# A change to a kernel

A Trainium2 kernel in raw Bass. Each change is traced through the code before it is run; then its result is given, and at the end why.

## The inputs

From the reference program:

~~~python
D_MODEL = 1024
BATCH = 1
SEQ = 128
DEPTH = 2
DEC_BATCH = 1
DEC_SEQ = 256
PAST_LEN = 128
GRID_W = 64
N_EVEN = (DEPTH + 1) // 2
N_ODD = DEPTH // 2
H_RET = 4
RET_DK = 128
RET_DV = 128
RET_W = H_RET * RET_DV
RET_CHUNK = 128
H_DIFF = 4
DIFF_QK = 64
DIFF_V = 128
DIFF_W = H_DIFF * DIFF_V
Q_BLOCK = 128
ROPE_BASE = 10000.0
HY_BANDS = 16
HY_EMB = 1 + 2 * HY_BANDS
HY_FH = 64
HY_DECAY_TARGET = 1e-2
HY_FAST = 0.3
HY_SLOW = 1.5
HY_SHIFT = 0.05
N_EXPERTS = 16
N_GROUPS = 4
TOP_K = 2
D_FF_EXPERT = 512
ALPHA = (2 * DEPTH) ** 0.25
BETA = (8 * DEPTH) ** -0.25
LN_EPS = 1e-5
kernel_name = 'hybrid_retention_diffattn_hyena_moe_diffusion_step'
~~~

The reference program's inputs, by name, type and shape:

~~~text
x_prompt: float32 [1, 128, 1024]
x_sample: float32 [1, 256, 1024]
cache_diff_k: float32 [1, 1, 128, 4, 128]
cache_diff_v: float32 [1, 1, 128, 4, 128]
state_ret_fwd: float32 [1, 1, 4, 128, 128]
state_ret_bwd: float32 [1, 1, 4, 128, 128]
c: float32 [1, 1024]
c_ctx: float32 [1024]
ada_w: float32 [2, 1024, 6144]
ada_b: float32 [2, 6144]
ln_w: float32 [2, 2, 1024]
ln_b: float32 [2, 2, 1024]
ev_w_in: float32 [1, 1024, 3584]
ev_w_out: float32 [1, 1024, 1024]
ret_decay_fwd: float32 [1, 4]
ret_decay_bwd: float32 [1, 4]
ret_gn_w: float32 [1, 512]
diff_lambda: float32 [1, 4, 64]
diff_subln_w: float32 [1, 128]
hy_w_in: float32 [1, 1024, 3072]
hy_conv_w: float32 [1, 3, 3072]
hy_conv_b: float32 [1, 3072]
hy_ffn_w1: float32 [1, 33, 64]
hy_ffn_b1: float32 [1, 64]
hy_ffn_w2: float32 [1, 64, 64]
hy_ffn_b2: float32 [1, 64]
hy_ffn_w3: float32 [1, 64, 2048]
hy_freq: float32 [1, 64]
hy_filter_bias: float32 [1, 1024]
hy_w_out: float32 [1, 1024, 1024]
router_w: float32 [1024, 16]
router_bias: float32 [16]
moe_w_gate: float32 [2, 16, 1024, 512]
moe_w_up: float32 [2, 16, 1024, 512]
moe_w_down: float32 [2, 16, 512, 1024]
~~~

## The kernel

This version passes the check below. Parts that the changes do not touch are left out, as marked.

~~~python
import math
from contextlib import ExitStack
import concourse.bass as bass
from concourse import mybir
import numpy as np
F32 = mybir.dt.float32
I32 = mybir.dt.int32
ACT = mybir.ActivationFunctionType
ALU = mybir.AluOpType
AX = mybir.AxisListType.X
P = 128
D = 1024
KT = D // P
NT = 3
T = NT * P
CTX = P
H = 4
EV_CHUNKS = 7
NE = 16
NG = 4
FT = 4
BLK = 64
HALF = 256
MAX_BLOCKS = NE + 2 * T // BLK
HY_T = 24
FH = 64
EMB = 33
ALPHA = 4 ** 0.25
EPS = 1e-5
LAM_INIT = 0.8 - 0.6 * math.exp(0.0)
QK_SCALE = 64 ** -0.5
BIG = 1e30
ROUND = 1.5 * 2.0 ** 23
TWO_PI_HI = 6.28125
TWO_PI_LO = 2 * math.pi - 6.28125
RING = 6
CHUNK = 4096
STAGING = RING - 1
ADA_ORDER = [(0, 0), (0, 1), (0, 3), (0, 2), (0, 4), (0, 5), (1, 0), (1, 1), (1, 2), (1, 3), (1, 4), (1, 5)]
COLUMN_PAIRS = [p for p in ADA_ORDER if p[1] not in (2, 5)]
GATE_PAIRS = [p for p in ADA_ORDER if p[1] in (2, 5)]
def pair_chunks(layer, q):
    return [("ada", layer, 2 * q), ("ada", layer, 2 * q + 1)]
def matrix_chunks(name, first, last):
    return [(name, 0, c) for c in range(first, last)]
BEFORE = (pair_chunks(0, 0) + pair_chunks(0, 1) + matrix_chunks("ev_in", 0, 3) + pair_chunks(0, 3) + matrix_chunks("ev_in", 3, 7)
          + pair_chunks(0, 2) + pair_chunks(0, 4) + matrix_chunks("ev_out", 0, 2) + pair_chunks(0, 5))
BETWEEN = (pair_chunks(1, 0) + pair_chunks(1, 1) + pair_chunks(1, 2) + pair_chunks(1, 3) + matrix_chunks("hy_in", 0, 6)
# ... lines 49 to 52 left out
CHUNKS = MOE1 + 3 * NE
def ring_slots():
    slots = [i % STAGING for i in range(len(BEFORE))] + [i % RING for i in range(3 * NE)]
    slots += [i % STAGING for i in range(len(BETWEEN))] + [i % RING for i in range(3 * NE)]
    seen = [0] * RING
    held, full, before = [None] * RING, [], []
    for n, slot in enumerate(slots):
        seen[slot] += 1
        full.append(16 * seen[slot])
        before.append(held[slot])
        held[slot] = n
    return slots, full, before
SLOT, FULL, PREVIOUS = ring_slots()
K_ID, K_TRI, K_ONE, K_KEYG, K_KEYE, K_WF, K_LEFT, K_J = 0, 128, 256, 384, 388, 404, 407, 408
K_N = 409
M_RELF, M_RELB, M_MF, M_MB, M_XI, M_XB, M_RC, M_RS, M_DC, M_DS = (
    0, 128, 256, 384, 512, 640, 768, 1024, 1280, 1408)
M_N = 1536
DFT_N = 1280
def constants():
# ... lines 73 to 94 left out
    for tile in range(2):
        t = np.arange(tile * P, tile * P + P)
        for width, c0, s0 in ((128, M_RC, M_RS), (64, M_DC, M_DS)):
            quarter = width // 4
            inv = (10000.0 ** (-np.arange(quarter, dtype=np.float32) / quarter)).astype(np.float32)
            for a, pos in enumerate((t // 64, t % 64)):
                ang = (pos[:, None].astype(np.float32) * inv[None, :]).astype(np.float64)
                for two in range(2):
# ... lines 103 to 106 left out
    for n, base, tiles in ((n_ctx, 0, 1), (n_smp, 256, 2)):
        for k, trig in enumerate((np.cos, np.sin)):
            for tile in range(tiles):
                width = tiles * P
# ... lines 111 to 125 left out
def trunk_program(nc, a, out):
    ctx = ExitStack()
    with ctx:
        def sb(name, shape, dt=F32):
            return ctx.enter_context(nc.sbuf_tensor(name, shape, dt))
        def sem(name):
            return ctx.enter_context(nc.semaphore(name))
        ring = sb("ring", [P, RING, CHUNK])
        x = sb("x", [P, NT, D])
        hT = sb("hT", [P, KT, T])
        arena = sb("arena", [P, 19456])
        keep = sb("keep", [P, K_N])
        small = sb("small", [P, 1664])
        idx = sb("idx", [P, 2 * NT], I32)
        table = sb("table", [1, NE + 1], I32)
        ada_bias = sb("ada_bias", [P, 512])
        bank = [ctx.enter_context(nc.psum_tensor(f"bank{i}", [P, 512], F32))[:, :] for i in range(8)]
        slots = nc.dram_tensor("slot_rows", [(MAX_BLOCKS + 2) * BLK, D], F32).ap()
        gates = nc.dram_tensor("gate_rows", [2, 2, 2, D], F32).ap()
        def at(off, *dims, rows=P, src=arena):
            n = math.prod(dims)
            v = src[0:rows, off:off + n]
            if len(dims) == 2:
                return v.rearrange("p (a b) -> p a b", b=dims[1])
            if len(dims) == 3:
                return v.rearrange("p (a b c) -> p a b c", b=dims[1], c=dims[2])
            return v
        top = [0]
        def tiny(*dims, rows=P):
            off = top[0]
            top[0] += math.prod(dims)
            return at(off, *dims, rows=rows, src=small)
        ident = keep[:, K_ID:K_ID + P]
        tri = keep[:, K_TRI:K_TRI + P]
        ones = keep[:, K_ONE:K_ONE + P]
        xf = x[:, :, :].rearrange("p t d -> p (t d)")
        hf = hT[:, :, :].rearrange("p k t -> p (k t)")
        router_w = tiny(KT, NE)
        router_b = tiny(NE)
        condT = tiny(KT * 2 + 64)
        modT = tiny(48, 2)
        gn_w = tiny(512)
        lam_in = tiny(4, 64)
        subln = tiny(P)
        decay = tiny(2 * H)
        lg = tiny(2 * H)
        lgt = tiny(4, 2 * H)
        g_chunk = tiny(2 * H)
        zeta = tiny(2, H)
        lam = tiny(4)
        stats = tiny(NT, 12)
        mv = tiny(NT, 2)
        sd = tiny(NT)
        rstd = tiny(NT)
        nmr = tiny(NT)
        hy_cols = tiny(104)
        ffn_cols = tiny(3, rows=FH)
        mod_rows = [ring[:, STAGING, q * 512:(q + 1) * 512] for q in range(6)]
        cond_rows = at(18432, P, rows=16)
        hy_rows = at(18560, P, rows=104)
        proj = at(0, NT, EV_CHUNKS, 512)
        QR, KR, VR, GR, QD, KD, VD = range(EV_CHUNKS)
        mixc = at(12288, M_N)
        qdT = at(10752, H, T)
        kdT = at(12288, H, T)
        ckT = at(13824, H, P)
        cv = at(14336, H, P)
        decay_T = at(14848, H, P)
        xi_f = at(15360, H, P)
        xi_b = at(15872, H, P)
        s0 = at(16384, 2, H, P)
        s1 = at(17408, 2, H, P)
        s_out = at(18432, 2, H, P)
        zeros = at(18432, D, rows=BLK)
        decay_bwd = s1[:, 0]
        qrT = at(0, H, T, src=hf)
        krT = at(1536, H, T, src=hf)
        rope_tmp = at(0, 512, src=xf)
        qxi = at(0, 4, H, P, src=xf)
        kz23 = at(2048, 2, 512, src=xf)
        ck_raw = at(2560, 512, src=xf)
        probs = at(0, 2, 2, 384, src=xf)
        adiff = at(1536, 2, 384, src=xf)
        adT = at(2304, 2, 384, src=xf)
        h_tok = at(0, NT, D)
        slot_in = at(3072, 512)
        slot_inT = at(4096, FT, 2, BLK)
        gu_rows = at(4608, 512)
        silu_g = at(5120, FT, BLK)
        act_T = at(5632, FT, BLK)
        slot_out = at(7168, 512)
        picked = at(8192, NT, 2, D)
        x0T = at(0, KT, T)
        ufT = at(3072, KT, T)
# ... lines 220 to 233 left out
        LN_AT = [(0, 4096), (14336, None), (6144, 10240), (14336, None)]
        R0 = 9000
        def rt(k, *dims):
            return at(R0 + 48 * k, *dims)
# ... lines 238 to 261 left out
        cond_act, condT_mm, condT_rdy = sem("cond_act"), sem("condT_mm"), sem("condT_ready")
        ada_mm, mod_row, modT_mm, modT_rdy = sem("ada_mm"), sem("mod_row"), sem("modT_mm"), sem("modT_ready")
        gate_out = [sem(f"gate_out{n}") for n in range(4)]
        xT_mm, hT_act, hT_dve = sem("xT_mm"), sem("hT_act"), sem("hT_dve")
        lg_rdy, tab_act, tab_dve = sem("lg_ready"), sem("tab_act"), sem("tab_dve")
# ... lines 267 to 282 left out
        MS = [{n: sem(f"{n}_{layer}") for n in (
            "row_in", "rowT_mm", "rowT", "gu_mm", "gu_out", "guT_mm", "silu", "act", "down_mm", "slot_evac",
            "slot_stored")} for layer in range(2)]
        fmm, farg, fsin = sem("filter_mm"), sem("filter_arg"), sem("filter_sin")
        hyc_mm, hyc = sem("hycols_mm"), sem("hycols")
# ... lines 288 to 299 left out
        OUT_DMAS = 4
        def cols(w, c):
            return w[:, c * 512:(c + 1) * 512].rearrange("(k p) n -> p k n", p=P)
        def chunk_of(n):
            return BEFORE[n] if n < MOE0 else BETWEEN[n - HYBRID1]
        def chunk_at(*what):
            return BEFORE.index(what) if what in BEFORE else HYBRID1 + BETWEEN.index(what)
        def chunk_src(n):
            name, layer, c = chunk_of(n)
            return cols(a[{"ada": "ada_w", "ev_in": "ev_w_in", "ev_out": "ev_w_out", "hy_in": "hy_w_in", "hy_out": "hy_w_out"}[name]][layer], c)
        def used(n):
            name, layer, c = chunk_of(n)
            if name == "ada":
                return ada_mm, ADA_ORDER.index((layer, c // 2)) + 1
            if name == "ev_in":
                return proj_mm, NT * (c + 1)
            if name == "hy_in":
                return hy_mm, 4 * (c + 1)
            return mix_mm[0 if name == "ev_out" else 1], NT * (c + 1)
        def full(n):
            return ring_full[SLOT[n]], FULL[n]
        def slot8(n):
            return ring[:, SLOT[n], :].rearrange("p (k n) -> p k n", k=KT)
        def slot4(n):
            return ring[:, SLOT[n], :].rearrange("p (k n) -> p k n", k=FT)
        def expert_matrix(sp, layer, e, s, j):
            src = a[("moe_w_gate", "moe_w_up", "moe_w_down")[j]][layer].rearrange("e d f -> (e d) f")
            rows = D if j < 2 else 512
            src = src[bass.ds(e * rows, rows), :].rearrange("(k p) n -> p k n", p=P)
            dst = slot8(s + j) if j < 2 else slot4(s + j)
            sp.dma_start(dst, src).then_inc(ring_full[SLOT[s + j]], 16)
        block = ctx.enter_context(nc.Block())
        def counter(eng, name, value):
            reg = eng.alloc_register(name)
            eng.reg_mov(reg, value)
            return reg
        def wait_counted(eng, semaphore, reg, step):
            eng.wait_ge(semaphore, reg)
            eng.reg_add(reg, reg, step)
        def ln_rows(pool, n):
            off = LN_AT[n][0]
            l, s = n // 2, n % 2
            g = at(off, 2, D)
            pool.wait_ge(gate_out[n], 32)
            for group in range(2):
                pool.dma_start(g[:, group, :], gates[l, s, group:group + 1, :].to_broadcast([P, D])).then_inc(lnrow_in, 16)
            pool.dma_start(at(off + 2 * D, D), a["ln_w"][l, s:s + 1, :].to_broadcast([P, D])).then_inc(lnrow_in, 16)
            pool.dma_start(at(off + 3 * D, D), a["ln_b"][l, s:s + 1, :].to_broadcast([P, D])).then_inc(lnrow_in, 16)
        def ln_sum(n, t):
            r = LN_AT[n][1]
            return picked[:, t, 0, :] if r is None else at(r + t * D, D)
        def pool_ln(pool, n):
            b = at(LN_AT[n][0] + 3 * D, D)
            pool.wait_ge(ln_w, n + 1)
            pool.tensor_tensor(x[:, 0, :], ln_sum(n, 0), b, ALU.add).then_inc(x_rdy, 1)
        def pool_gates(pool, n):
            l, q = GATE_PAIRS[n]
            pool.wait_ge(mod_row, ADA_ORDER.index((l, q)) + 1)
            for odd in range(2):
                pool.dma_start(gates[l, n % 2, :, odd * 512:odd * 512 + 512],
                               mod_rows[q][odd * 64:odd * 64 + 2, :]).then_inc(gate_out[n], 16)
        def pool_moe(pool, l):
            S = MS[l]
            pool.wait_ge(idx_rdy, 2 * (l + 1))
            pool.wait_ge(htok_act, 6 * (l + 1))
            if l == 0:
                pool.wait_ge(zeroed, 16 * ZERO_DMAS)
            for r in range(2):
                for t in range(NT):
                    pool.indirect_dma_start(slots[:, :], bass.IndirectOffsetOnAxis(ap=idx[:, r * NT + t:r * NT + t + 1], axis=0),
                                            h_tok[:, t, :], None).then_inc(scattered, 16)
            pool.wait_ge(table_rdy, l + 1)
            blocks = pool.value_load(table[0:1, NE:NE + 1], min_val=NE, max_val=MAX_BLOCKS)
            pool.wait_ge(scattered, 16 * 6 * (l + 1))
            def row_halves(block):
                for half in range(2):
                    pool.dma_start(slot_in[half * BLK:(half + 1) * BLK, :],
                                   slots[bass.ds(block * BLK, BLK), half * 512:half * 512 + 512]).then_inc(S["row_in"], 16)
            row_halves(0)
            if l == 1:
                pool_gates(pool, 3)
                ln_rows(pool, 3)
            with pool.Fori(1, blocks + 1) as b:
                pool.wait_ge(S["rowT_mm"], b)
                row_halves(b)
            pool.wait_ge(S["row_in"], blocks * 32 + 32)
            pool.wait_ge(S["slot_stored"], blocks * 32 + 32)
            pool.wait_ge(S["rowT"], blocks + 1)
            pool.tensor_tensor(idle, wsel[:, 0, 0:1], wsel[:, 0, 0:1], ALU.add).then_inc(idle_set, 1)
            pool.wait_ge(idle_set, l + 1)
            for t in range(NT):
                for r in range(2):
                    pool.indirect_dma_start(picked[:, t, r, :], None, slots[:, :],
                                            bass.IndirectOffsetOnAxis(ap=idx[:, r * NT + t:r * NT + t + 1], axis=0)).then_inc(gathered[t], 16)
        def hy_half_loads(pool, half):
            for k in range(2):
                pool.dma_start(w3[half][:, k, :], a["hy_ffn_w3"][0][:, k * D + half * 512:k * D + half * 512 + 512]).then_inc(taps_in[half], 16)
            pool.dma_start(win[half], a["c_win"][:, half * 512:half * 512 + 512].rearrange("(t p) n -> p t n", p=P)).then_inc(taps_in[half], 16)
        ROPED = (QR, KR, QD, KD)
        def act_proj_count(c):
            return sum(1 if k in ROPED else NT for k in range(c + 1))
        def dve_proj_count(c):
            return sum(2 if k in ROPED else 0 for k in range(c + 1))
        def act_ada(act, l, q, b):
            act.wait_ge(ada_mm, ADA_ORDER.index((l, q)) + 1)
            act.activation(mod_rows[q], b, ACT.Copy).then_inc(mod_row, 1)
        def pe_condition(pe):
            pe.wait_ge(cond_act, 1)
            pe.transpose(bank[7][:, 0:16], cond_rows, ident[0:16, 0:16]).then_inc(condT_mm, 1)
            pe.wait_ge(condT_rdy, 1)
        def pe_ada(pe, l, q, b):
            chunks = [chunk_at("ada", l, 2 * q + odd) for odd in range(2)]
            for n in chunks:
                pe.wait_ge(*full(n))
            for k in range(KT):
                for odd, n in enumerate(chunks):
                    pe.matmul(b[64 * odd:64 * odd + 64, :], condT[:, 2 * k:2 * k + 64], slot8(n)[:, k, :],
                              start=k == 0, stop=False)
            for odd in range(2):
                i = 12 * l + 2 * q + odd
                last = pe.matmul(b[64 * odd:64 * odd + 64, :], ident[:, i:i + 1].to_broadcast([P, 64]), ada_bias[:, :], start=False, stop=True)
            last.then_inc(ada_mm, 1)
        def pe_ada_columns(pe, l, q, b):
            pe.wait_ge(mod_row, ADA_ORDER.index((l, q)) + 1)
            for j in range(4):
                last = pe.transpose(b[:, j * P:(j + 1) * P], mod_rows[q][:, j * P:(j + 1) * P], ident)
            last.then_inc(modT_mm, 1)
        def dve_ada_columns(dve, l, q, b):
            dve.wait_ge(modT_mm, COLUMN_PAIRS.index((l, q)) + 1)
            src = b.rearrange("p (j o s) -> p o j s", j=4, o=2)[:, :, :, 0:2]
            dst = modT[:, 8 * q:8 * q + 8, :].rearrange("p (o j) g -> p o j g", o=2)
            if q in (0, 3):
                dve.tensor_copy(dst, src).then_inc(modT_rdy, 1)
            else:
                dve.tensor_scalar(dst, src, 1.0, None, ALU.add).then_inc(modT_rdy, 1)
        def pe_modulate(pe, m):
            for k in range(KT):
                if k >= 4:
                    pe.wait_ge(hT_dve if k % 2 else hT_act, 4 * m + (k - 4) // 2 + 1)
                for t in range(NT):
                    if k == 0 and m > 0:
                        pe.wait_ge(x_rdy, NT * (m - 1) + t + 1)
                    last = pe.transpose(bank[3 + k % 4][:, t * P:(t + 1) * P], x[:, t, k * P:(k + 1) * P], ident)
                last.then_inc(xT_mm, 1)
        def pe_projections(pe):
            pe.wait_ge(hT_act, 4)
            pe.wait_ge(hT_dve, 4)
            for c in range(EV_CHUNKS):
                n = chunk_at("ev_in", 0, c)
                pe.wait_ge(*full(n))
                if c >= 2:
                    pe.wait_ge(proj_act, act_proj_count(c - 2))
                    pe.wait_ge(proj_dve, dve_proj_count(c - 2))
                for t in range(NT):
                    for k in range(KT):
                        last = pe.matmul(bank[3 * (c % 2) + t], hT[:, k, t * P:(t + 1) * P], slot8(n)[:, k, :],
                                         start=k == 0, stop=k == KT - 1)
                    last.then_inc(proj_mm, 1)
                if c == 2:
                    pe_ada(pe, 0, 3, bank[6])
                if c == 3:
                    pe_ada_columns(pe, 0, 3, bank[6])
        QKT = [(QR, qrT), (KR, krT), (QD, qdT), (KD, kdT)]
        def pe_mixer(pe):
            pe.wait_ge(proj_act, act_proj_count(6))
            pe.wait_ge(proj_dve, dve_proj_count(6))
            for u in range(16):
# ... lines 467 to 469 left out
                for t in range(NT):
                    last = pe.transpose(bank[u % 8][:, t * P:(t + 1) * P], proj[:, t, c, (u % 4) * P:(u % 4 + 1) * P], ident)
                last.then_inc(qkT_mm, 1)
            pe.wait_ge(ck_in, 16)
            pe.wait_ge(qkT_act, 5)
            for h in range(H):
                last = pe.transpose(bank[0][:, h * P:(h + 1) * P], ck_raw[:, h * P:(h + 1) * P], ident)
            last.then_inc(qkT_mm, 1)
            pe.wait_ge(qkT_act, 9)
            pe.wait_ge(qkT_dve, 8)
            for t in range(NT):
                for h in range(H):
                    last = pe.matmul(bank[t][:, h * P:(h + 1) * P], krT[:, h, t * P:(t + 1) * P], qrT[:, h, t * P:(t + 1) * P],
                                     start=True, stop=True)
                last.then_inc(rsc_mm, 1)
            for s, (kz, t) in enumerate(KZ):
                pe.wait_ge(kz_dve, s + 1)
                for h in range(H):
                    last = pe.matmul(bank[3 + s][:, h * P:(h + 1) * P], kz[:, h * P:(h + 1) * P], proj[:, t, VR, h * P:(h + 1) * P],
                                     start=True, stop=True)
                last.then_inc(kv_mm, 1)
            pe.wait_ge(rsc_dve, 5)
            pe.wait_ge(kv_dve, 2)
            pe.wait_ge(mix_in, 16 * MIX_DMAS)
            for t in range(NT):
                b = bank[(7, 5, 6)[t]]
                for h in range(H):
                    o = b[:, h * P:(h + 1) * P]
                    pe_last = t == 0
                    last = pe.matmul(o, proj[:, t, QD, h * P:(h + 1) * P], proj[:, t, VR, h * P:(h + 1) * P], start=True, stop=pe_last)
                    if t:
                        fwd, bwd = (s0[:, 0], s1[:, 1]) if t == 1 else (s1[:, 0], s0[:, 1])
                        pe.matmul(o, qxi[:, 2 * (t - 1), h, :], fwd[:, h, :], start=False, stop=False)
                        last = pe.matmul(o, qxi[:, 2 * (t - 1) + 1, h, :], bwd[:, h, :], start=False, stop=True)
                last.then_inc(ret_mm, 1)
            pe.wait_ge(kv_act, 2)
            def scores(u):
# ... lines 507 to 509 left out
                for r in range(2):
                    q = qdT[64 * r:64 * r + 64, h, t * P:(t + 1) * P]
                    b = bank[2 * (u % 2) + r]
                    if t == 0:
                        last = pe.matmul(b[:, 0:P], q, kdT[64 * r:64 * r + 64, h, 0:P], start=True, stop=True)
                    else:
                        pe.matmul(b[:, 0:2 * P], q, kdT[64 * r:64 * r + 64, h, P:T], start=True, stop=True)
                        last = pe.matmul(b[:, 2 * P:3 * P], q, ckT[64 * r:64 * r + 64, h, :], start=True, stop=True)
                last.then_inc(dsc_mm, 1)
            def to_keys(u):
                t = u // H
                pe.wait_ge(dcomb, u + 1)
                if u >= 1:
                    pe.wait_ge(daT, u)
                for j in range(1 if t == 0 else 3):
                    last = pe.transpose(bank[4][:, j * P:(j + 1) * P], adiff[:, u % 2, j * P:(j + 1) * P], ident)
                last.then_inc(daT_mm, 1)
            def values(u):
                t, h = divmod(u, H)
                pe.wait_ge(daT, u + 1)
                vs = [proj[:, 0, VD]] if t == 0 else [proj[:, 1, VD], proj[:, 2, VD], cv.rearrange("p h e -> p (h e)")]
                for j, v in enumerate(vs):
                    last = pe.matmul(bank[5 + t][:, h * P:(h + 1) * P], adT[:, u % 2, j * P:(j + 1) * P], v[:, h * P:(h + 1) * P],
                                     start=j == 0, stop=j == len(vs) - 1)
                last.then_inc(dpv_mm, 1)
            scores(0)
            scores(1)
            pe_ada(pe, 0, 2, bank[4])
            pe.wait_ge(mod_row, ADA_ORDER.index((0, 2)) + 1)
            for u in range(12):
                if u < 10:
# ... lines 541 to 549 left out
            for k in range(KT):
                if k == 4:
                    pe.wait_ge(mod_row, ADA_ORDER.index((0, 4)) + 1)
                for t in range(NT):
                    src = proj[:, t, QR if k < 4 else QD, (k % 4) * P:(k % 4 + 1) * P]
                    last = pe.transpose(bank[k][:, t * P:(t + 1) * P], src, ident)
                last.then_inc(cT_mm, 1)
            pe.wait_ge(cT_act, 4)
# ... lines 558 to 562 left out
        def pe_output(pe, n0, src, done):
            for half in range(2):
                pe.wait_ge(*full(n0 + half))
                for t in range(NT):
                    for k in range(KT):
                        last = pe.matmul(bank[2 * t + half], src[:, k, t * P:(t + 1) * P], slot8(n0 + half)[:, k, :],
                                         start=k == 0, stop=k == KT - 1)
                    last.then_inc(done, 1)
        def pe_moe(pe, l, first):
            S = MS[l]
# ... lines 573 to 581 left out
            for u in range(6):
                t, half = divmod(u, 2)
                for j in range(4):
                    last = pe.transpose(bank[u][:, j * P:(j + 1) * P], hT[:, 4 * half + j, t * P:(t + 1) * P], ident)
                last.then_inc(htok_mm, 1)
            pe.wait_ge(mask_rdy, l + 1)
# ... lines 588 to 594 left out
            if l == 1:
                pe_ada(pe, 1, 5, bank[5])
                pe.wait_ge(mod_row, len(ADA_ORDER))
            pe.wait_ge(table_rdy, l + 1)
            def rows_to_channels():
                wait_counted(pe, S["row_in"], rows_due, 32)
                for j in range(FT):
                    last = pe.transpose(bank[0][:, j * P:(j + 1) * P], slot_in[:, j * P:(j + 1) * P], ident)
                last.then_inc(S["rowT_mm"], 1)
            def gate_and_up(s, half, k):
                for side, w in enumerate((slot8(s), slot8(s + 1))):
                    last = pe.matmul(bank[1 + half][side * BLK:(side + 1) * BLK, 0:HALF], slot_inT[:, k % 4, k // 4, :],
                                     w[:, k, half * HALF:(half + 1) * HALF], start=k == 0, stop=k == KT - 1)
                return last
            def features(b, half):
                pe.wait_ge(S["gu_out"], b * 2 + (half + 1))
                for f in (2 * half, 2 * half + 1):
                    last = pe.transpose(bank[3 + half][:, f % 2 * P:(f % 2 + 1) * P], gu_rows[:, f * P:(f + 1) * P], ident)
                last.then_inc(S["guT_mm"], 1)
            def down(s, f):
                for half in range(2):
                    last = pe.matmul(bank[5][half * BLK:(half + 1) * BLK, :], act_T[:, f, :],
                                     slot4(s + 2)[:, f, half * 512:half * 512 + 512], start=f == 0, stop=f == FT - 1)
                return last
# ... lines 619 to 651 left out
        def pe_hyena(pe):
            pe.wait_ge(hT_act, 4 * 3)
            pe.wait_ge(hT_dve, 4 * 3)
            for c in range(HY_T):
# ... lines 656 to 659 left out
                if c == 2:
                    pe.wait_ge(dft_in, 16 * 4)
                    pe.matmul(bank[7][0:FH, 0:T], w1, feat, start=True, stop=True).then_inc(fmm, 1)
                if c == 5:
                    pe.wait_ge(fsin, 1)
                    pe.matmul(bank[7][0:FH, 0:T], w2, sinT, start=True, stop=True).then_inc(fmm, 1)
                for k in range(KT):
                    last = pe.matmul(bank[c % 3][:, 0:T], slot8(n)[:, k, (c % 4) * P:(c % 4 + 1) * P], hT[:, k, :],
# ... lines 668 to 671 left out
            def taps(u):
                pe.wait_ge(taps_in[u // NT], 16 * 3)
                for semaphore, value in tap_banks_read[u]:
                    pe.wait_ge(semaphore, value)
                for r in range(2):
                    last = pe.matmul(bank[tap_bank(u) + r], sinT[:, u % NT * P:(u % NT + 1) * P], w3[u // NT][:, r, :],
                                     start=True, stop=True)
                last.then_inc(tap_mm, 1)
            tap_banks_read = [[], [], [(tap_dve, 1)], [(us_dve, 2)], [(us_dve, 3), (inv_dve, 4)], [(tap_dve, 4)]]
            def input_to_tokens(half):
                if half:
                    pe.wait_ge(ut_act, NT)
                for t in range(NT):
                    for j in range(4):
                        last = pe.transpose(bank[4 + t][:, j * P:(j + 1) * P], ufT[:, 4 * half + j, t * P:(t + 1) * P], ident)
                    last.then_inc(ut_mm, 1)
# ... lines 688 to 736 left out
        def tap_bank(u):
            return 2 * (u % 2)
        def us_bank(m):
            return 2 * (m % 2)
        def inv_bank(u):
            return 0 if u % 2 else 7
        last_dft = [None]
        def pe_dft(pe, o, src, m, comp):
            if m == 0:
                last_dft[0] = pe.matmul(o, dft[:, comp * P:(comp + 1) * P], src[:, 0, :], start=True, stop=True)
                return
            for t in range(2):
                off = 256 + (comp * 2 + t) * 256 + (m - 1) * P
                last_dft[0] = pe.matmul(o, dft[:, off:off + P], src[:, 1 + t, :], start=t == 0, stop=t == 1)
        KZ = [(proj[:, 1, KD, :], 0), (proj[:, 2, KD, :], 0), (kz23[:, 0, :], 1), (kz23[:, 1, :], 2)]
        MIX_DMAS = 3
        ZERO_STEP = 6
        ZERO_DMAS = (MAX_BLOCKS + 2) // ZERO_STEP
        CONST_ALL = 16 * 6
        def chain(eng, s, count):
            def link(ins):
                count[0] += 1
                ins.then_inc(s, 1)
                eng.wait_ge(s, count[0])
            return link
        def filter_sine(act, i):
            act.wait_ge(farg, i + 1)
            act.activation(sinT, arg, ACT.Sin).then_inc(fsin, 1)
        def hy_dst(c):
            return x0T[:, c, :] if c < 8 else ufT[:, c - 8, :] if c < 16 else vT[:, c % 2, :]
        def mod_cols(m):
            sh = 24 * (m % 2)
            return (lambda k, g: modT[:, sh + 8 + k, g:g + 1]), (lambda k, g: modT[:, sh + k, g:g + 1])
        def act_modulate(act, m):
            scale, shift = mod_cols(m)
            act.wait_ge(modT_rdy, 2 * (m + 1))
            for k in range(0, KT, 2):
                act.wait_ge(xT_mm, KT * m + k + 1)
                for g, ts in enumerate((slice(0, P), slice(P, T))):
                    last = act.activation(hT[:, k, ts], bank[3 + k % 4][:, ts], ACT.Identity, bias=shift(k, g), scale=scale(k, g))
                last.then_inc(hT_act, 1)
        def dve_modulate(dve, m):
            scale, shift = mod_cols(m)
            dve.wait_ge(modT_rdy, 2 * (m + 1))
            for k in range(1, KT, 2):
                dve.wait_ge(xT_mm, KT * m + k + 1)
                for g, ts in enumerate((slice(0, P), slice(P, T))):
                    last = dve.tensor_scalar(hT[:, k, ts], bank[3 + k % 4][:, ts], scale(k, g), shift(k, g), ALU.mult, ALU.add)
                last.then_inc(hT_dve, 1)
        def act_ln(act, n):
            if n == 1:
                act_ada(act, 1, 0, bank[0])
            if n % 2:
                for t in range(NT):
                    if n == 1 and t == 2:
                        act_ada(act, 1, 1, bank[1])
                    act.wait_ge(gathered[t], 32 * (n // 2 + 1))
                    act.activation(ln_sum(n, t), ln_sum(n, t), ACT.Copy, scale=wsel[:, 0, t:t + 1]).then_inc(ln_first, 1)
            for t in range(NT):
                act.wait_ge(ln_var, NT * n + t + 1)
# ... lines 797 to 809 left out
            def gated_half(t, half):
                hs = slice(half * 512, half * 512 + 512)
                return dve.tensor_tensor(ln_sum(n, t)[:, hs], bank[2 * t + half], g[:, 0 if t == 0 else 1, hs], ALU.mult)
# ... lines 813 to 840 left out
            def centre(t):
                dve.wait_ge(ln_var, NT * n + t + 1)
                link(dve.scalar_tensor_tensor(ln_sum(n, t), ln_sum(n, t), mv[:, t, 0:1], w, ALU.subtract, ALU.mult))
            def rescale(t):
                dve.wait_ge(ln_sd, NT * n + t + 1)
                link(dve.reciprocal(rstd[:, t:t + 1], sd[:, t:t + 1]))
                dve.wait_ge(x_rdy, NT * n + t)
                dve.scalar_tensor_tensor(x[:, t, :], ln_sum(n, t), rstd[:, t:t + 1], b, ALU.mult, ALU.add).then_inc(x_rdy, 1)
# ... lines 849 to 855 left out
        def act_moe(act, l):
            S = MS[l]
            act.wait_ge(rlog_mm, l + 1)
            act.activation(score.rearrange("p t e -> p (t e)"), bank[7][:, 0:NT * NE], ACT.Sigmoid).then_inc(rscore, 1)
            for u in range(6):
                act.wait_ge(htok_mm, 6 * l + u + 1)
                act.activation(h_tok[:, u // 2, (u % 2) * 512:(u % 2) * 512 + 512], bank[u], ACT.Copy).then_inc(htok_act, 1)
            if l == 1:
                act_ada(act, 1, 5, bank[5])
# ... lines 865 to 868 left out
            with act.Fori(0, blocks) as b:
                for half in range(2):
                    act.wait_ge(S["gu_mm"], b * 2 + (half + 1))
                    act.activation(gu_rows[:, half * HALF:(half + 1) * HALF], bank[1 + half][:, 0:HALF], ACT.Copy).then_inc(S["gu_out"], 1)
                    act.wait_ge(S["guT_mm"], b * 2 + (half + 1))
                    act.activation(silu_g[:, 2 * half:2 * half + 2, :],
# ... lines 875 to 877 left out
                act.wait_ge(S["slot_stored"], b * 32 + 32)
                act.activation(slot_out, bank[5], ACT.Copy).then_inc(S["slot_evac"], 1)
                act.wait_ge(S["slot_evac"], b + 2)
                for half in range(2):
# ... lines 882 to 884 left out
        def dve_moe(dve, link, l):
            S = MS[l]
            dve.wait_ge(rscore, l + 1)
            dve.wait_ge(router_in, 32)
            link(dve.tensor_tensor(sel, score, router_b.rearrange("p (o e) -> p o e", o=1).to_broadcast([P, NT, NE]), ALU.add))
            s4 = sel.rearrange("p t (g q) -> p (t g) q", q=4)
            dve.tensor_tensor(hi2, s4[:, :, 0:4:2], s4[:, :, 1:4:2], ALU.max)
# ... lines 892 to 897 left out
            def first_max(o, src, key, n):
                link(dve.tensor_reduce(rmx, src, AX, ALU.max))
                mb = rmx.rearrange("p (t o) -> p t o", o=1).to_broadcast([P, NT, n])
                link(dve.tensor_tensor(o, src, mb, ALU.is_equal))
                link(dve.tensor_tensor(o, o, key.rearrange("p (o e) -> p o e", o=1).to_broadcast([P, NT, n]), ALU.mult))
                link(dve.tensor_reduce(rmx, o, AX, ALU.max))
                link(dve.tensor_tensor(o, o, mb, ALU.is_equal))
# ... lines 905 to 908 left out
            link(dve.tensor_tensor(selm.rearrange("p t (g q) -> p (t g) q", q=4), s4,
                                   pen.rearrange("p (g o) -> p g o", o=1).to_broadcast([P, NT * NG, 4]), ALU.add))
            key = keep[:, K_KEYE:K_KEYE + NE]
            first_max(oh0, selm, key, NE)
            link(dve.scalar_tensor_tensor(selm, oh0, -BIG, selm, ALU.mult, ALU.add))
            first_max(oh1, selm, key, NE)
            dve.tensor_tensor(mask, oh0, oh1, ALU.add).then_inc(mask_rdy, 1)
            for r, oh in enumerate((oh0, oh1)):
                link(dve.tensor_tensor(eq, oh, score, ALU.mult))
                link(dve.tensor_reduce(wsel[:, r, :], eq, AX, ALU.add))
# ... lines 919 to 934 left out
            dve.tensor_copy(table[0:1, :], base[0:1, :]).then_inc(table_rdy, 1)
            b3 = base[:, 0:NE].rearrange("p (o e) -> p o e", o=1).to_broadcast([P, NT, NE])
            pos = bank[6][:, 0:NT * NE].rearrange("p (t e) -> p t e", e=NE)
            link(dve.scalar_tensor_tensor(soff, b3, float(BLK), pos, ALU.mult, ALU.add))
            for r, oh in enumerate((oh0, oh1)):
                link(dve.tensor_tensor(eq, oh, soff, ALU.mult))
                link(dve.tensor_reduce(slot_f[:, r, :], eq, AX, ALU.add))
# ... lines 942 to 945 left out
            def gated(half):
                up = bank[3 + half][:, 0:2 * P].rearrange("p (f s) -> p f s", f=2)[:, :, BLK:2 * BLK]
                return dve.tensor_tensor(act_T[:, 2 * half:2 * half + 2, :], silu_g[:, 2 * half:2 * half + 2, :], up, ALU.mult)
            dve.wait_ge(S["rowT_mm"], 1)
            dve.tensor_copy(flat, bank[0]).then_inc(S["rowT"], 1)
            with dve.Fori(0, blocks) as b:
                dve.wait_ge(S["silu"], b * 2 + 1)
                gated(0).then_inc(S["act"], 1)
                dve.wait_ge(S["rowT_mm"], b + 2)
                dve.wait_ge(S["gu_mm"], b * 2 + 2)
                dve.tensor_copy(flat, bank[0]).then_inc(S["rowT"], 1)
                dve.wait_ge(S["silu"], b * 2 + 2)
                gated(1).then_inc(S["act"], 1)
        @block.sync
        def _(sp):
            for dst, src in ((cond_rows[0:8, :], a["c_ctx"].rearrange("(k p) -> k p", p=P)),
                             (cond_rows[8:16, :], a["c"][0].rearrange("(k p) -> k p", p=P)), (keep[:, :], a["c_keep"])):
                sp.dma_start(dst, src).then_inc(first_in, 16)
            sp.wait_ge(bias_zero, 1)
            sp.dma_start(ada_bias[0:24, :], a["ada_b"].rearrange("l (c n) -> (l c) n", n=512)).then_inc(first_in, 16)
            def load(n):
                before = PREVIOUS[n]
                if before is not None and MOE0 <= before < HYBRID1:
                    expert_through(0, (before - MOE0) // 3, (before - MOE0) % 3)
                elif before is not None:
                    sp.wait_ge(*used(before))
                sp.dma_start(slot8(n), chunk_src(n)).then_inc(ring_full[SLOT[n]], 16)
            def expert_through(layer, e, j):
                ends = sp.value_load(table[0:1, bass.ds(e + 1, 1)], min_val=1, max_val=MAX_BLOCKS)
                if j < 2:
                    sp.wait_ge(MS[layer]["gu_mm"], ends * 2)
                else:
                    sp.wait_ge(MS[layer]["down_mm"], ends)
            def load_moe(layer, first):
                for e in range(2):
                    for j in range(3):
                        n = first + 3 * e + j
                        if SLOT[n] == STAGING:
                            sp.wait_ge(modT_mm, 4 * (layer + 1))
                            sp.wait_ge(gate_out[2 * layer], 32)
                            sp.wait_ge(gate_out[2 * layer + 1], 32)
                        else:
                            sp.wait_ge(*used(PREVIOUS[n]))
                        expert_matrix(sp, layer, e, first + 3 * e, j)
                sp.wait_ge(table_rdy, layer + 1)
                with sp.Fori(1, NE // 2) as pair:
                    for e in range(2):
                        for j in range(3):
                            if j != 1:
                                expert_through(layer, pair * 2 + (e - 2), j)
                            expert_matrix(sp, layer, pair * 2 + e, first + 3 * e, j)
            for n in range(MOE0):
                load(n)
            load_moe(0, MOE0)
            for n in range(HYBRID1, MOE1):
                load(n)
            load_moe(1, MOE1)
            for t in range(NT):
                sp.wait_ge(x_rdy, 3 * NT + t + 1)
                sp.dma_start(out[0][0] if t == 0 else out[1][0, (t - 1) * P:t * P, :], x[:, t, :]).then_inc(x_out, 16)
            sp.wait_ge(x_out, 16 * NT)
            sp.wait_ge(out_done, 16 * OUT_DMAS)
        @block.gpsimd
        def gpsimd_program(pool):
            pool.dma_start(mixc, a["c_mix"]).then_inc(mixc_in, 16)
            pool.dma_start(router_w, a["router_w"].rearrange("(k p) e -> p k e", p=P)).then_inc(router_in, 16)
            pool.dma_start(router_b, a["router_bias"].rearrange("(o e) -> o e", o=1).to_broadcast([P, NE])).then_inc(router_in, 16)
            pool.dma_start(s0[:, 0], a["state_ret_fwd"][0, 0].rearrange("h d e -> d h e")).then_inc(mix_in, 16)
            pool.dma_start(s0[:, 1], a["state_ret_bwd"][0, 0].rearrange("h d e -> d h e")).then_inc(mix_in, 16)
            pool.dma_start(cv, a["cache_diff_v"][0, 0]).then_inc(mix_in, 16)
            pool.wait_ge(hyc_mm, 1)
            pool.memset(zeros, 0.0).then_inc(zero_rdy, 1)
            pool.wait_ge(zero_rdy, 1)
            rows = slots.rearrange("(b r) n -> r b n", r=BLK)
            for b in range(0, MAX_BLOCKS + 2, ZERO_STEP):
                pool.dma_start(rows[:, b:b + ZERO_STEP, :],
                               zeros.rearrange("p (o n) -> p o n", o=1).to_broadcast([BLK, ZERO_STEP, D])).then_inc(zeroed, 16)
            pool.wait_ge(xT_mm, KT)
            pool.dma_start(ck_raw, a["cache_diff_k"][0, 0].rearrange("t h d -> t (h d)")).then_inc(ck_in, 16)
# ... lines 1025 to 1060 left out
        def tensor_program(pe):
# ... lines 1062 to 1067 left out
            pe.wait_ge(hy_in_s, 16 * 5)
            pe.transpose(bank[7][:, 128:232], hy_rows, ident[0:104, 0:104]).then_inc(hyc_mm, 1)
            pe.wait_ge(x_in, 32)
            pe_modulate(pe, 0)
# ... lines 1072 to 1089 left out
        def scalar_program(act):
            link = chain(act, act_chain, [0])
            one_dma = [
                (decay[:, 0:H], a["ret_decay_fwd"].to_broadcast([P, H])),
                (decay[:, H:2 * H], a["ret_decay_bwd"].to_broadcast([P, H])),
                (lam_in.rearrange("p a b -> p (a b)"), a["diff_lambda"].rearrange("o a b -> o (a b)").to_broadcast([P, 256])),
                (subln, a["diff_subln_w"].to_broadcast([P, P])),
                (gn_w, a["ret_gn_w"].to_broadcast([P, 512])),
            ]
            act.wait_ge(first_in, 16 * 4)
            act.activation(cond_rows, cond_rows, ACT.Silu).then_inc(cond_act, 1)
            act.dma_start(x[:, 0, :], a["x_prompt"][0]).then_inc(x_in, 16)
            act.dma_start(x[:, 1:3, :], a["x_sample"][0].rearrange("(t p) d -> p t d", p=P)).then_inc(x_in, 16)
            for dst, src in one_dma:
                act.dma_start(dst, src).then_inc(const_in, 16)
            act.dma_start(hy_rows[0:72, :], a["hy_conv_w"][0].rearrange("w (c p) -> (w c) p", p=P)).then_inc(hy_in_s, 16)
            act.dma_start(hy_rows[72:96, :], a["hy_conv_b"][0].rearrange("(c p) -> c p", p=P)).then_inc(hy_in_s, 16)
            act.dma_start(hy_rows[96:104, :], a["hy_filter_bias"][0].rearrange("(c p) -> c p", p=P)).then_inc(hy_in_s, 16)
            for j, name in enumerate(("hy_freq", "hy_ffn_b1", "hy_ffn_b2")):
                act.dma_start(ffn_cols[:, j:j + 1], a[name][0].rearrange("(p o) -> p o", o=1)).then_inc(const_in if j == 0 else hy_in_s, 16)
            act_ada(act, 0, 0, bank[0])
# ... lines 1111 to 1127 left out
            for c in range(EV_CHUNKS):
                for t in range(1 if c in ROPED else NT):
                    act.wait_ge(proj_mm, NT * c + t + 1)
                    act.activation(proj[:, t, c, :], bank[3 * (c % 2) + t], ACT.Silu if c == GR else ACT.Copy).then_inc(proj_act, 1)
                if c == 2:
                    act_ada(act, 0, 3, bank[6])
            for u in range(0, 17, 2):
                act.wait_ge(qkT_mm, u + 1)
                if u < 16:
                    act.activation(QKT[u // 4][1][:, u % 4, :], bank[u % 8][:, 0:T], ACT.Copy).then_inc(qkT_act, 1)
                else:
                    act.activation(ckT.rearrange("p h t -> p (h t)"), bank[0], ACT.Copy).then_inc(qkT_act, 1)
            for s in range(2):
                act.wait_ge(kv_mm, s + 1)
                act.wait_ge(zeroed, 16 * ZERO_DMAS)
                act.activation(s_out[:, s].rearrange("p h e -> p (h e)"), bank[3 + s], ACT.Copy).then_inc(kv_act, 1)
            for t in range(NT):
                act.wait_ge(ret_var, t + 1)
                act.activation(hsd_[:, t, :], hmv[:, t, :, 1], ACT.Sqrt, bias=eps_col, scale=1.0).then_inc(ret_sd, 1)
            def exps(u):
                t = u // H
                n = P if t == 0 else 3 * P
                act.wait_ge(dmax, u + 1)
                if u >= 2:
                    act.wait_ge(dcomb, u - 1)
                for r in range(2):
                    last = act.activation(probs[:, u % 2, r, 0:n], bank[2 * (u % 2) + r][:, 0:n], ACT.Exp,
                                          bias=nmx[:, u, r:r + 1], scale=QK_SCALE, accum_out=ssum[:, u, r:r + 1])
                last.then_inc(dexp, 1)
# ... lines 1157 to 1160 left out
            for u in range(12):
# ... lines 1162 to 1164 left out
                n = P if u < H else 3 * P
                act.activation(adT[:, u % 2, 0:n], bank[4][:, 0:n], ACT.Copy).then_inc(daT, 1)
                if u < 10:
                    exps(u + 2)
# ... lines 1169 to 1172 left out
            for k in range(0, KT, 2):
                act.wait_ge(cT_mm, k + 1)
                act.activation(hT[:, k, :], bank[k][:, 0:T], ACT.Copy).then_inc(cT_act, 1)
            act_ln(act, 0)
            act_modulate(act, 1)
# ... lines 1178 to 1192 left out
            for half in range(2):
                for t in range(NT):
                    act.wait_ge(ut_mm, NT * half + t + 1)
                    act.activation(u_tok[:, t, :], bank[4 + t], ACT.Copy).then_inc(ut_act, 1)
                if half:
                    act_ada(act, 1, 4, bank[6])
                for m in range(NT):
                    for comp in range(2):
                        act.wait_ge(sp_mm, 2 * (NT * half + m) + comp + 1)
                        act.activation(spec[:, comp, m, :], bank[2 + comp], ACT.Copy, scale=keep[:, K_WF + m:K_WF + m + 1]).then_inc(sp_act, 1)
            act_ln(act, 2)
            act_modulate(act, 3)
# ... lines 1205 to 1207 left out
        def vector_program(dve):
            link = chain(dve, dve_chain, [0])
            dve.memset(ada_bias[:, :], 0.0).then_inc(bias_zero, 1)
            dve.memset(eps_col, EPS)
            dve.memset(condT[:, 2 * KT:], 0.0)
# ... lines 1213 to 1246 left out
            for c in ROPED:
# ... lines 1248 to 1251 left out
                for t in (1, 2):
# ... lines 1253 to 1262 left out
                    link(last)
                    dve.tensor_tensor(dst, dst, rope_tmp, ALU.add).then_inc(proj_dve, 1)
                    dve.wait_ge(proj_dve, dve_proj_count(c) - 2 + t)
            for u in range(1, 16, 2):
# ... lines 1267 to 1269 left out
            for s, (kz, t) in enumerate(KZ):
                dve.tensor_tensor(kz.rearrange("p (h d) -> p h d", h=H), proj[:, t, KR, :].rearrange("p (h d) -> p h d", h=H),
                                  zeta[:, s % 2, :].rearrange("p (h o) -> p h o", o=1).to_broadcast([P, H, P]), ALU.mult).then_inc(kz_dve, 1)
            dve.wait_ge(qkT_act, 8)
            for t in (1, 2):
# ... lines 1275 to 1304 left out
            def row_max(u):
                n = P if u < H else 3 * P
                dve.wait_ge(dsc_mm, u + 1)
                for r in range(2):
                    last = dve.tensor_reduce(mx[:, u, r:r + 1], bank[2 * (u % 2) + r][:, 0:n], AX, ALU.max)
                link(last)
                dve.tensor_scalar(nmx[:, u, :], mx[:, u, :], -QK_SCALE, None, ALU.mult).then_inc(dmax, 1)
            def combine(u):
                n = P if u < H else 3 * P
                dve.wait_ge(dexp, u + 1)
                link(dve.reciprocal(rsum[:, u, :], ssum[:, u, :]))
                link(dve.tensor_scalar(rsum[:, u, 1:2], rsum[:, u, 1:2], lam[:, 0:1], None, ALU.mult))
                if u >= 2:
                    dve.wait_ge(daT_mm, u - 1)
                link(dve.tensor_scalar(adiff[:, u % 2, 0:n], probs[:, u % 2, 1, 0:n], rsum[:, u, 1:2], None, ALU.mult))
                dve.scalar_tensor_tensor(adiff[:, u % 2, 0:n], probs[:, u % 2, 0, 0:n], rsum[:, u, 0:1], adiff[:, u % 2, 0:n],
                                         ALU.mult, ALU.add).then_inc(dcomb, 1)
# ... lines 1322 to 1357 left out
            def filter_argument(i):
                dve.wait_ge(fmm, i + 1)
                if i:
                    dve.wait_ge(fsin, 1)
                link(dve.tensor_scalar(arg, bank[7][0:FH, 0:T], ffn_cols[:, 1 + i:2 + i], ffn_cols[:, 0:1], ALU.add, ALU.mult))
                link(dve.tensor_scalar(turns, arg, 1 / (2 * math.pi), ROUND, ALU.mult, ALU.add))
                link(dve.tensor_scalar(turns, turns, ROUND, None, ALU.subtract))
                link(dve.scalar_tensor_tensor(arg, turns, -TWO_PI_HI, arg, ALU.mult, ALU.add))
                link(dve.scalar_tensor_tensor(arg, turns, -TWO_PI_LO, arg, ALU.mult, ALU.add))
                dve.tensor_scalar(arg, arg, 3.1415925, -3.1415925, ALU.min, ALU.max).then_inc(farg, 1)
# ... lines 1368 to 1430 left out
_INS = ['x_prompt', 'x_sample', 'cache_diff_k', 'cache_diff_v', 'state_ret_fwd', 'state_ret_bwd', 'c', 'c_ctx',
# ... lines 1432 to 1435 left out
_OUTS = [(1, 128, 1024), (1, 256, 1024), (1, 1, 128, 4, 128), (1, 1, 128, 4, 128), (1, 1, 4, 128, 128), (1, 1, 4, 128, 128)]
def kernel(**inputs):
# ... lines 1438 to 1441 left out
    for name, value in [(n, inputs[n]) for n in _INS] + list(constants().items()):
        v = np.ascontiguousarray(value)
        arrays[f"in_{name}_dram"] = v
        args[name] = nc.dram_tensor(f"in_{name}_dram", v.shape, mybir.dt.from_np(v.dtype), kind="ExternalInput").ap()
    outs = [nc.dram_tensor(f"out_{i}_dram", shape, F32, kind="ExternalOutput").ap() for i, shape in enumerate(_OUTS)]
# ... lines 1447 to 1450 left out
~~~

## The check

Each version is built for the chip and then run in the instruction-level simulator with its race detector on. The run must end, and the outputs must be finite and agree with the reference within bounds. A version can fail by a data race, a semaphore race, a deadlock, NaN or inf, wrong values, a read of memory that it has not written, or a refusal by the build. The simulator fills memory that was never written with NaN and refuses most reads of bytes that still belong to an earlier tile.

## Change 1, to the kernel above

~~~diff
--- before.py
+++ after.py
@@ -162,7 +162,7 @@
         hf = hT[:, :, :].rearrange("p k t -> p (k t)")
         router_w = tiny(KT, NE)
         router_b = tiny(NE)
-        condT = tiny(KT * 2 + 64)
+        condT = tiny(KT * 2 + 32)
         modT = tiny(48, 2)
         gn_w = tiny(512)
         lam_in = tiny(4, 64)
@@ -180,7 +180,7 @@
         nmr = tiny(NT)
         hy_cols = tiny(104)
         ffn_cols = tiny(3, rows=FH)
-        mod_rows = [ring[:, STAGING, q * 512:(q + 1) * 512] for q in range(6)]
+        mod_rows = [ring[:, STAGING, q * HALF:(q + 1) * HALF] for q in range(6)]
         cond_rows = at(18432, P, rows=16)
         hy_rows = at(18560, P, rows=104)
         proj = at(0, NT, EV_CHUNKS, 512)
@@ -340,7 +340,7 @@
             off = LN_AT[n][0]
             l, s = n // 2, n % 2
             g = at(off, 2, D)
-            pool.wait_ge(gate_out[n], 32)
+            pool.wait_ge(gate_out[n], 64)
             for group in range(2):
                 pool.dma_start(g[:, group, :], gates[l, s, group:group + 1, :].to_broadcast([P, D])).then_inc(lnrow_in, 16)
             pool.dma_start(at(off + 2 * D, D), a["ln_w"][l, s:s + 1, :].to_broadcast([P, D])).then_inc(lnrow_in, 16)
@@ -355,9 +355,9 @@
         def pool_gates(pool, n):
             l, q = GATE_PAIRS[n]
             pool.wait_ge(mod_row, ADA_ORDER.index((l, q)) + 1)
-            for odd in range(2):
-                pool.dma_start(gates[l, n % 2, :, odd * 512:odd * 512 + 512],
-                               mod_rows[q][odd * 64:odd * 64 + 2, :]).then_inc(gate_out[n], 16)
+            for j in range(4):
+                pool.dma_start(gates[l, n % 2, :, j * HALF:j * HALF + HALF],
+                               mod_rows[q][j * 32:j * 32 + 2, :]).then_inc(gate_out[n], 16)
         def pool_moe(pool, l):
             S = MS[l]
             pool.wait_ge(idx_rdy, 2 * (l + 1))
@@ -402,7 +402,7 @@
             return sum(2 if k in ROPED else 0 for k in range(c + 1))
         def act_ada(act, l, q, b):
             act.wait_ge(ada_mm, ADA_ORDER.index((l, q)) + 1)
-            act.activation(mod_rows[q], b, ACT.Copy).then_inc(mod_row, 1)
+            act.activation(mod_rows[q], b[:, 0:HALF], ACT.Copy).then_inc(mod_row, 1)
         def pe_condition(pe):
             pe.wait_ge(cond_act, 1)
             pe.transpose(bank[7][:, 0:16], cond_rows, ident[0:16, 0:16]).then_inc(condT_mm, 1)
@@ -412,22 +412,23 @@
             for n in chunks:
                 pe.wait_ge(*full(n))
             for k in range(KT):
-                for odd, n in enumerate(chunks):
-                    pe.matmul(b[64 * odd:64 * odd + 64, :], condT[:, 2 * k:2 * k + 64], slot8(n)[:, k, :],
+                for j in range(4):
+                    pe.matmul(b[32 * j:32 * j + 32, 0:HALF], condT[:, 2 * k:2 * k + 32], slot8(chunks[j // 2])[:, k, j % 2 * HALF:j % 2 * HALF + HALF],
                               start=k == 0, stop=False)
-            for odd in range(2):
-                i = 12 * l + 2 * q + odd
-                last = pe.matmul(b[64 * odd:64 * odd + 64, :], ident[:, i:i + 1].to_broadcast([P, 64]), ada_bias[:, :], start=False, stop=True)
+            for j in range(4):
+                i = 12 * l + 2 * q + j // 2
+                last = pe.matmul(b[32 * j:32 * j + 32, 0:HALF], ident[:, i:i + 1].to_broadcast([P, 32]),
+                                 ada_bias[:, j % 2 * HALF:j % 2 * HALF + HALF], start=False, stop=True)
             last.then_inc(ada_mm, 1)
         def pe_ada_columns(pe, l, q, b):
             pe.wait_ge(mod_row, ADA_ORDER.index((l, q)) + 1)
-            for j in range(4):
+            for j in range(2):
                 last = pe.transpose(b[:, j * P:(j + 1) * P], mod_rows[q][:, j * P:(j + 1) * P], ident)
             last.then_inc(modT_mm, 1)
         def dve_ada_columns(dve, l, q, b):
             dve.wait_ge(modT_mm, COLUMN_PAIRS.index((l, q)) + 1)
-            src = b.rearrange("p (j o s) -> p o j s", j=4, o=2)[:, :, :, 0:2]
-            dst = modT[:, 8 * q:8 * q + 8, :].rearrange("p (o j) g -> p o j g", o=2)
+            src = b[:, 0:2 * P].rearrange("p (j o s) -> p o j s", j=2, o=4)[:, :, :, 0:2]
+            dst = modT[:, 8 * q:8 * q + 8, :].rearrange("p (o j) g -> p o j g", o=4)
             if q in (0, 3):
                 dve.tensor_copy(dst, src).then_inc(modT_rdy, 1)
             else:
~~~

### Trace

1. Hunks in order.
 - `condT` shrinks from 80 to 48 columns of `small`.
 - `mod_rows[q]` becomes 256 columns of ring slot 5 (`STAGING`), so six of them span columns 0 to 1536.
 - `ln_rows` waits for 64 on `gate_out[n]`.
 - `pool_gates` issues four DMAs of 256 columns from rows 0, 32, 64 and 96, each adding 16 to `gate_out[n]`.
 - `act_ada` copies `b[:, 0:HALF]`.
 - `pe_ada` writes four 32-partition by 256-column outputs in one bank, from halves of two chunks, plus four bias matmuls.
 - `pe_ada_columns` makes two transposes instead of four.
 - `dve_ada_columns` reads 256 columns with j=2, o=4.

2. Does every `condT` read stay inside and initialised? The stationary operand is `condT[:, 2 * k:2 * k + 32]`: k=0 gives 0..31, k=3 gives 6..37, k=7 gives 14..45. The tile has 48 columns. `dve.memset(condT[:, 2*KT:], 0.0)` follows the tile's end and zeroes 16..47. The writer of columns 0..15 lies in left-out lines, and its target is unchanged by the diff. `small` needs 32 columns less, so the later `tiny` offsets move down together. Nothing is lost here.

3. Are the new matmul operands legal? Each output is 32 partitions at 0, 32, 64 or 96 and 256 fp32 columns, which is 1 KiB of one 2 KiB bank. The contraction is over 128 partitions starting at 0. The Trainium skill's tensor engine page allows column tile positions at those four starts and describes column tiling through exactly such output slices. The stationary operand has 32 columns, matching M=32. The bias operand `ident[:, i:i + 1].to_broadcast([P, 32])` is the old form, narrower.

4. Do four interleaved groups in one bank destroy each other's accumulation? For k=0 each of j=0..3 has `start=True`. The skill's PSUM page says that such a matmul clears the bits of the bank only in the 32-partition quadrants it writes, and each j owns one quadrant. So j=1 clears quadrant 1 and leaves quadrant 0's first product. From k=1 to 7 and in the bias pass `start=False`, and each adds into its own quadrant. The column tiles share row groups, so the row-tile hazard does not apply. The increment on the last matmul (j=3) covers the earlier ones, because matmuls complete in program order.

5. Are the values placed correctly? For j=0 the moving operand is chunk 2q, columns 0..255; j=1 takes 256..511; j=2 and j=3 take chunk 2q+1. Thus rows 32j and 32j+1 hold channels 256j to 256j+255 for the two conditions. The bias row is 12l + 2q + j//2 with the matching half of its 512 columns: for l=1, q=5, j=3 it is row 23, columns 256..511, and rows 0..23 are loaded. The remaining rows of each quadrant come from later `condT` columns and zeros, and are finite.

6. Do the columns land in the right `modT` entries? Transpose j puts channel-in-quarter 128j+p on partition p, with row 32o+s at bank column 128j+32o+s. The source rearrange uses (j o s) = (2, 4, 32) and keeps s = 0..1. The destination rearrange uses (o j), so entry 2o+j receives channel 256o+128j+p = 128(2o+j)+p. For o=3, j=1 that is entry 7. The first 256 bank columns were written by both transposes, so no stale column is read. `pe_ada_columns` still increments `modT_mm` once per pair, so its count of 4 per layer stands.

7. Is the gate row complete in DRAM? The four DMAs j=0..3 write columns 0, 256, 512 and 768 onward, 256 wide, from partitions 32j..32j+1. The ACT copy fills all 128 partitions of `mod_rows[q]` before `mod_row` rises, and the pool waits on that. `ln_rows` waits for 64, which is 4 x 16, so its broadcast reads follow all four writes.

8. Who else waits on `gate_out`? `load_moe` does, and the diff leaves it alone:
`sp.wait_ge(gate_out[2 * layer], 32)` and
`sp.wait_ge(gate_out[2 * layer + 1], 32)`.
Before, two DMAs gave exactly 32, the full total. Now the total is 64. The four DMAs are issued back to back in `pool_gates` with no wait between them, so the semaphore may reach 32 from any two of them, or from parts of all four: each DMA contributes 16 single increments, and the skill's DMA page warns that DMAs in flight sharing one semaphore can satisfy a count before any given one has landed. The wait at 32 therefore no longer names a set of finished DMAs.

9. What does that wait protect? In the layer 0 loop, e=1, j=2 gives n = MOE0+5, with `SLOT[n]` = 5 = `STAGING`. Then `expert_matrix` writes `slot4` of slot 5, all 4096 columns, over `mod_rows`. The gate DMAs for q=2 read columns 512..767 and those for q=5 read 1280..1535 of that slot. With two gate DMAs of pair (0,5) still reading, the expert load may overwrite their source.

10. Does another line close the order? `sp.wait_ge(modT_mm, 4 * (layer + 1))` covers PE reads for column pairs only. The loads at n = MOE0..MOE0+4 wait on `used(PREVIOUS[n])`, which are PE counters (`ada_mm`, `mix_mm` and the like), and the gate rows feed no matmul of that kind. `table_rdy`, which does come after the normalisation, is waited for only after this loop. `ln_rows` with 64 orders the pool queue, not SP. Parts of the pool program are left out, but SP's own printed waits before this load contain nothing that follows the third and fourth gate DMAs. The same gap exists for layer 1 with `gate_out[3]`. The suspicion stands.

11. Could the version hang instead? All waits are at or below their totals: 64 in `ln_rows`, 32 in `load_moe`. No wait is unreachable.

12. Weighing. The layout, quadrants, transposes and gate columns are consistent; the one defect is the pair of waits left at 32 in `load_moe`. The first thing met is the wait itself, which can be satisfied by different subsets of four unordered increments of 16, on every schedule. The overwrite of slot 5 against the gate DMAs' reads is the data race that follows from it, one instruction later. A semaphore race is the forecast, a data race the nearest alternative.

Verdict before the run: it fails with a semaphore race (chance of passing: 5 in 100).

### Result

The version failed with a semaphore race.

~~~text
SemaphoreRace: SP (I-106) waits for semaphore $122 gate_out0 >= 32, which can be met by Pool (I-449) (incremented it to 16), Pool (I-450) (incremented it to 32) and also by Pool (I-451) (incremented it to 48), Pool (I-452) (incremented it to 64): on hardware the wait may pass after either.
~~~

## Trying a fix

Step 8 found it: the message's I-106 is SP's `gate_out0 >= 32` in `load_moe`, and Pool's I-449 to I-452 are the four gate DMAs reaching 64. Both waits there, `gate_out[2 * layer]` and `gate_out[2 * layer + 1]`, must ask for 64, as `ln_rows` does.

~~~diff
--- before.py
+++ after.py
@@ -984,6 +984,6 @@
                         if SLOT[n] == STAGING:
                             sp.wait_ge(modT_mm, 4 * (layer + 1))
-                            sp.wait_ge(gate_out[2 * layer], 32)
-                            sp.wait_ge(gate_out[2 * layer + 1], 32)
+                            sp.wait_ge(gate_out[2 * layer], 64)
+                            sp.wait_ge(gate_out[2 * layer + 1], 64)
                         else:
                             sp.wait_ge(*used(PREVIOUS[n]))
~~~

At 64 each wait needs all four increments of its semaphore, so no subset can meet it, and the load into slot 5 follows every gate read. The total of each `gate_out[n]` is 4 x 16 = 64, so no new deadlock should arise. The risk left is a hidden `gate_out` wait, or a reader of the old row layout, in left-out lines; the printed arithmetic is consistent, so a pass is likely. Chance of passing: 90 in 100.

The patched version passed the check.

The passing run confirms that 64 on both `gate_out` waits in `load_moe` removes the race, and that the new gate layout agrees with the reference; the patched version was not run on a chip. It cures the fault: SP now waits for the full total of each pair. No part of the change is given up. The message names only `gate_out0`. The `2 * layer + 1` line was not run alone, but `pool_gates` gives its semaphore the same total of 64 from four DMAs.

## Why change 1 failed

The Trainium skill's DMA page decides the case: only the full count means that all data landed, and DMAs in flight together can fill a partial one. Before the change 32 was that full count, from two DMAs of 16. A chip could be harmed too: the expert load may replace gate rows that a DMA is still reading, giving wrong gates (not run; whether some other wait prevents this rests partly on left-out lines).

The trace in hindsight. Step 8 decided it. A small step is false: step 12 puts the overwrite "one instruction later", but after the reported `gate_out0` wait stands the `gate_out[1]` wait, and only then the `expert_matrix` load. The other deciding counts hold on recounting: 48 columns of `condT`, last read 14..45, four column pairs per layer, n = MOE0+5 in slot 5. In step 10, the place of `table_rdy` after the normalisation rests partly on left-out lines, as does the order of the `pool_gates` calls. The result settles the doubt of step 8, and the patched version shows that the layout checked in steps 2 to 7 gets through the simulator. The overwrite of step 9 was not reported.

To carry over. When a change alters how many DMAs add to one semaphore, find every wait on that semaphore on every queue and check its count against the new increments. When a wait is left at the old count, it can race where an increment that it does not count is ordered neither after the wait nor after the increments that it counts, as `gate_out0` did here with four DMAs issued back to back.
